# A change to a kernel

A Trainium2 kernel in raw Bass. Each change is traced through the code before it is run; then its result is given, and at the end why.

## The inputs

From the reference program:

~~~python
D_MODEL = 1024
BATCH = 1
SEQ = 1024
DEPTH = 1
DEC_BATCH = 8
DEC_SEQ = 1
PAST_LEN = 2048
PAGE_SIZE = 128
HEAD_DIM = 64
N_HEADS_SB = 8
SB_WIDTH = N_HEADS_SB * HEAD_DIM
SB_BLOCK = 128
SB_BIAS_INIT = -6.0
DIL_CONFIGS = ((128, 1), (512, 4), (2048, 16))
N_DIL_GROUPS = len(DIL_CONFIGS)
HEADS_PER_GROUP = 4
DIL_GROUP_WIDTH = HEADS_PER_GROUP * HEAD_DIM
DIL_WIDTH = N_DIL_GROUPS * DIL_GROUP_WIDTH
IN_SPLITS = (SB_WIDTH,) * 3 + (DIL_WIDTH,) * 3 + (D_MODEL,) * 2
IN_WIDTH = sum(IN_SPLITS)
ROPE_THETA = 10000.0
RMS_EPS = 1e-6
N_EXPERTS = 64
N_EXPERT_GROUPS = 8
TOPK_GROUPS = 4
TOP_K = 8
D_EXPERT = 256
D_SHARED = 256
ROUTED_SCALE = 2.5
MOE_BLOCK_PROMPT = 128
MOE_BLOCK_SAMPLE = 8
kernel_name = 'hybrid_stickbreak_dilated_moe_step'
F32 = jnp.float32
_drawn_inputs = setup_inputs
def setup_inputs(seed: int = 0) -> dict:
    key = jax.random.key(seed)
    ks = iter(jax.random.split(key, 32))
    def nrm(shape, scale=1.0):
        return jax.random.normal(next(ks), shape, jnp.float32) * scale
    def gain(shape):
        return 1.0 + nrm(shape, 0.02)
    n_pages = PAST_LEN // PAGE_SIZE
    n_used = DEC_BATCH * n_pages
    n_pool = n_used + max(1, n_used // 4)
    inp = {}
    inp['x_prompt'] = nrm((BATCH, SEQ, D_MODEL))
    inp['x_sample'] = nrm((DEC_BATCH, DEC_SEQ, D_MODEL))
    inp['cache_sb_kv'] = nrm((DEPTH, n_pool, PAGE_SIZE, 2, N_HEADS_SB, HEAD_DIM))
    inp['page_table'] = jax.random.permutation(next(ks), n_pool)[:n_used].reshape(DEC_BATCH, n_pages).astype(jnp.int32)
    for g, (win, _) in enumerate(DIL_CONFIGS):
        inp['cache_win%d_kv' % g] = nrm((DEPTH, DEC_BATCH, min(win, PAST_LEN), 2, HEADS_PER_GROUP, HEAD_DIM))
    inp['norm1_g'] = gain((DEPTH, D_MODEL))
    inp['w_in'] = nrm((DEPTH, D_MODEL, IN_WIDTH), D_MODEL ** -0.5)
    inp['qn_g'] = gain((DEPTH, HEAD_DIM))
    inp['kn_g'] = gain((DEPTH, HEAD_DIM))
    inp['sb_bias'] = SB_BIAS_INIT + nrm((DEPTH, N_HEADS_SB), 0.1)
    inp['w_br_a'] = nrm((DEPTH, SB_WIDTH, D_MODEL), SB_WIDTH ** -0.5)
    inp['w_br_b'] = nrm((DEPTH, DIL_GROUP_WIDTH, D_MODEL), DIL_GROUP_WIDTH ** -0.5)
    inp['w_out'] = nrm((DEPTH, D_MODEL, D_MODEL), D_MODEL ** -0.5)
    inp['norm2_g'] = gain((DEPTH, D_MODEL))
    inp['w_router'] = nrm((DEPTH, D_MODEL, N_EXPERTS), D_MODEL ** -0.5)
    inp['router_bias'] = nrm((DEPTH, N_EXPERTS), 0.01)
    inp['w_e_gate'] = nrm((DEPTH, N_EXPERTS, D_MODEL, D_EXPERT), D_MODEL ** -0.5)
    inp['w_e_up'] = nrm((DEPTH, N_EXPERTS, D_MODEL, D_EXPERT), D_MODEL ** -0.5)
    inp['w_e_down'] = nrm((DEPTH, N_EXPERTS, D_EXPERT, D_MODEL), D_EXPERT ** -0.5)
    inp['w_s_gate'] = nrm((DEPTH, D_MODEL, D_SHARED), D_MODEL ** -0.5)
    inp['w_s_up'] = nrm((DEPTH, D_MODEL, D_SHARED), D_MODEL ** -0.5)
    inp['w_s_down'] = nrm((DEPTH, D_SHARED, D_MODEL), D_SHARED ** -0.5)
    return inp
def setup_inputs(seed=0):
    import zlib
    import numpy as np
    out = dict(_drawn_inputs(seed))
    spreads = {}
    factors = {'qn_g': 3.554, 'kn_g': 3.178}
    for name, (base, spread) in spreads.items():
        noise = np.random.default_rng([zlib.crc32(name.encode()), seed]).standard_normal(out[name].shape)
        drawn = base * np.exp(spread * noise) if base else spread * noise
        out[name] = __import__('jax').numpy.asarray(drawn.astype(out[name].dtype))
    for name, factor in factors.items():
        out[name] = (out[name] * factor).astype(out[name].dtype)
    return out
~~~

## The kernel

This version passes the check below. Parts that the changes do not touch are left out, as marked.

~~~python
import math
from contextlib import ExitStack
import numpy as np
import concourse.bass as bass
from concourse import mybir
ALU = mybir.AluOpType
ACT = mybir.ActivationFunctionType
F32 = mybir.dt.float32
F32R = mybir.dt.float32r
I32 = mybir.dt.int32
AX_X = mybir.AxisListType.X
P = 128
D = 1024
S = 1024
NS = 8
T = S + NS
NT = S // P + 1
PAST = 2048
PAGE = 128
NPAGES = PAST // PAGE
HD = 64
SBH = 8
SBW = SBH * HD
WIN = (128, 512, 2048)
DIL = (1, 4, 16)
NG = 3
GH = 4
GW = GH * HD
DW = NG * GW
KC = D // P
E = 64
EG = 8
PER = E // EG
TOPG = 4
TOPK = 8
DE = 256
BLK = 160
QT = 4
TURN = 2
NBLK = -(-((T * TOPK + E * (BLK - 1)) // BLK) // TURN) * TURN
SLOTS = NBLK * BLK
EPS = 1e-6
BIG = 1e30
def rows_of(t):
    return P if t < NT - 1 else NS
ORDER = (0, 1, 2, 6, 7, 3, 4, 5)
def plan_projection():
    items = []
    for n in ORDER:
        width = 512 if n < 7 else 256
        for t in range(NT):
            items.append(dict(n=n, t=t, w=width, normed=3 <= n <= 5,
                              turned=n in (0, 1, 3, 4, 5) and t < NT - 1))
    return items
TURN_BASE = {0: 0, 1: 4, 3: 8, 4: 12, 5: 16}
def build(nc, a, o):
# ... lines 57 to 59 left out
    def dram(name, shape, dt=F32):
        return nc.dram_tensor(name, shape, dt).ap()
    scratch = dict(
# ... lines 63 to 70 left out
        sz=dram("sz_scratch", [P, NS * NPAGES * SBH]),
        h2=dram("h2_scratch", [T + BLK, D]),
        table=dram("table_scratch", [SLOTS, 2], I32),
        eb=dram("eb_scratch", [1, NBLK + 1], I32),
    )
    with ExitStack() as ctx:
        sb = lambda name, shape, dt=F32: ctx.enter_context(nc.sbuf_tensor(name, shape, dt))
        held = []
        def semaphore(name):
            held.append(nc.alloc_semaphore(name=name))
            return held[-1]
# ... lines 82 to 86 left out
        with ExitStack() as attention:
            turned = attention.enter_context(nc.sbuf_tensor("turned", [P, 20, S], F32))
            phase_project(nc, a, o, scratch, ident, turned)
            oT = attention.enter_context(nc.sbuf_tensor("oT", [P, SBH // 2, T], F32))
            odT = attention.enter_context(nc.sbuf_tensor("odT", [P, GW // P, T], F32))
# ... lines 92 to 101 left out
def phase_project(nc, a, o, sc, ident, turned):
# ... lines 103 to 105 left out
    NI = len(items)
    NSTAGE = 4
    w_view = a["w_in"][0].rearrange("(p c) n -> p c n", c=KC)
    NK = len(ORDER)
    RING = 9
    GP = 4
    NPC = NPAGES // GP
    NKB = 2
    NCH = NS * NPC
# ... lines 115 to 117 left out
    with ExitStack() as ctx:
        sb = lambda name, shape, dt=F32: ctx.enter_context(nc.sbuf_tensor(name, shape, dt))
        sem = sc["semaphore"]
# ... lines 121 to 148 left out
        pP = ctx.enter_context(nc.psum_tensor("pP", [P, 4, 512], F32))
        pH = ctx.enter_context(nc.psum_tensor("pH", [P, D], F32))
        pT = ctx.enter_context(nc.psum_tensor("pT", [P, 2, 512], F32))
# ... lines 152 to 186 left out
        def width_of(u):
            return 512 if ORDER[u // KC] < 7 else 256
        def rawT(t):
            return raw[:, t % 2, :].rearrange("p (c t) -> p c t", t=P)[:, :, :rows_of(t)]
        def w_raw(u):
            return wraw[:, u % KC, :width_of(u)]
        def w_hi(u):
            return wring[:, u % RING, 0, :width_of(u)]
        def w_lo(u):
            return wring[:, u % RING, 1, :width_of(u)]
# ... lines 197 to 221 left out
        with nc.Block() as block:
            @block.sync
            def _(sp):
                def load_x(t):
                    m = rows_of(t)
                    src = a["x_prompt"][0, t * P:t * P + P] if t < NT - 1 else a["x_sample"][:, 0]
                    sp.dma_start(xin[:m, t % 2, :], src).then_inc(x_in[t % 2], 16)
                def load_keys(n):
                    s, c = divmod(n, NPC)
                    if n >= NKB:
                        sp.wait_ge(s_prod_ready, n - NKB + 1)
                    if c == 0:
                        sp.dma_start(q[:, s % 2, :], sc["samp"][s:s + 1, 0:SBW].broadcast_to([P, SBW])).then_inc(q_in[s % 2], 16)
                    for j in range(GP):
                        pg = sp.value_load(pages[0:1, n * GP + j:n * GP + j + 1], min_val=0, max_val=n_pool - 1)
                        sp.dma_start(kbuf[:, n % NKB, j, :], pool_kv[bass.ds(pg, 1), :, 0, :].rearrange("n p d -> (n p) d")).then_inc(k_in[n % NKB], 16)
                load_x(0)
                sp.dma_start(gain[:, :], a["norm1_g"].broadcast_to([P, D])).then_inc(gain_in, 16)
# ... lines 240 to 282 left out
                def low_w(u):
                    pool.wait_ge(w_hi_ready, u + 1)
                    pool.tensor_tensor(w_lo(u), w_raw(u), w_hi(u).bitcast(F32), ALU.subtract).then_inc(w_lo_ready, 1)
# ... lines 286 to 302 left out
                def load_w(u):
                    if u >= KC:
                        act.wait_ge(w_lo_ready, u - KC + 1)
                    c0 = ORDER[u // KC] * 512
                    act.dma_start(w_raw(u), w_view[:, u % KC, c0:c0 + width_of(u)]).then_inc(w_in[u % KC], 16)
                def split_w(u):
                    act.wait_ge(w_in[u % KC], 16 * (u // KC + 1))
                    if u >= RING:
                        k, c = divmod(u - RING, KC)
                        if c == KC - 1:
                            act.wait_ge(p_ready, NT * (k + 1))
                        else:
                            act.wait_ge(w_used, (KC - 1) * k + c + 1)
                    act.activation(w_hi(u), w_raw(u), ACT.Copy).then_inc(w_hi_ready, 1)
                def square(t):
                    m = rows_of(t)
                    act.wait_ge(x_in[t % 2], 16 * (t // 2 + 1))
                    act.activation(junk[:m, :], xin[:m, t % 2, :], ACT.Square, accum_out=ss[:m, t:t + 1]).then_inc(ss_ready, 1)
                    act.wait_ge(ss_ready, t + 1)
                    act.activation(rms[:m, t:t + 1], ss[:m, t:t + 1], ACT.Sqrt, scale=1.0 / D, bias=eps[:m, :]).then_inc(rms_ready, 1)
                def take_hT(t):
                    m = rows_of(t)
                    act.wait_ge(hT_psum, t + 1)
                    if t >= 2:
                        act.wait_ge(ht_out[t % 2], 16 * (t // 2))
                        act.wait_ge(lo_ready, t - 1)
                    act.activation(rawT(t), pH[:, :].rearrange("p (c t) -> p c t", t=P)[:, :, :m], ACT.Copy).then_inc(raw_ready, 1)
                    act.wait_ge(raw_ready, t + 1)
                    act.activation(hT_hi[:, :, t * P:t * P + m], rawT(t), ACT.Copy).then_inc(hi_ready, 1)
# ... lines 332 to 384 left out
            def _(dve):
                steps = [0]
                def chain(ins):
                    steps[0] += 1
                    ins.then_inc(dve_step, 1)
                    dve.wait_ge(dve_step, steps[0])
                def scale_x(t):
                    m = rows_of(t)
                    r = rstd[:m, t:t + 1]
                    dve.wait_ge(rms_ready, t + 1)
                    chain(dve.reciprocal(r, rms[:m, t:t + 1]))
                    if t >= 2:
                        dve.wait_ge(hT_psum, t - 1)
                    dve.scalar_tensor_tensor(h[:m, t % 2, :], xin[:m, t % 2, :], r, gain[:m, :], ALU.mult, ALU.mult).then_inc(h_ready, 1)
                def take_low(t):
                    m = rows_of(t)
                    dve.wait_ge(hi_ready, t + 1)
                    dve.tensor_tensor(hT_lo[:, :, t * P:t * P + m], rawT(t),
                                      hT_hi[:, :, t * P:t * P + m].bitcast(F32), ALU.subtract).then_inc(lo_ready, 1)
                def norm(i):
# ... lines 405 to 419 left out
                    A = ropeA[:m, :].rearrange("p (h a d) -> p h a d", a=2, d=32)
                    B = ropeB[:m, :].rearrange("p (h a d) -> p h a d", a=2, d=32)
# ... lines 422 to 428 left out
                def score_keys(n):
                    s, c = divmod(n, NPC)
                    if c == 0:
                        dve.wait_ge(q_in[s % 2], 16 * (s // 2 + 1))
                    dve.wait_ge(k_in[n % NKB], 16 * GP * (n // NKB + 1))
                    if n:
                        dve.wait_ge(s_score_ready, n)
                    dve.tensor_tensor(prod, kbuf[:, n % NKB], q[:, s % 2, :].unsqueeze(1).broadcast_to([P, GP, SBW]),
                                      ALU.mult).then_inc(s_prod_ready, 1)
                    dve.wait_ge(s_prod_ready, n + 1)
                    dve.tensor_reduce(s_z[:, s, c * GP:(c + 1) * GP, :].rearrange("p a h -> p (a h)"),
                                      prod.rearrange("p a (h d) -> p (a h) d", d=HD), AX_X, ALU.add).then_inc(s_score_ready, 1)
# ... lines 441 to 458 left out
            def _(pe):
                def turn_h(t):
                    m = rows_of(t)
                    pe.wait_ge(h_ready, t + 1)
                    if t >= 1:
                        pe.wait_ge(raw_ready, t)
                    hv = h[:m, t % 2, :].rearrange("p (q c) -> p c q", c=KC)
                    for c in range(KC):
                        last = pe.transpose(pH[:, c * P:c * P + m], hv[:, c, :], ident[:m, :m])
                    last.then_inc(hT_psum, 1)
# ... lines 469 to 471 left out
                for i in range(NI + 2):
                    if i < NI:
# ... lines 474 to 479 left out
                        for c in range(KC):
                            u = i // NT * KC + c
                            if t == 0:
                                pe.wait_ge(w_lo_ready, u + 1)
                            hi, lo = hT_hi[:, c, t * P:t * P + m], hT_lo[:, c, t * P:t * P + m]
                            pe.matmul(pP[:m, i % 4, :w], hi, w_hi(u), start=(c == 0), stop=False)
                            pe.matmul(pP[:m, i % 4, :w], hi, w_lo(u), start=False, stop=False)
                            last = pe.matmul(pP[:m, i % 4, :w], lo, w_hi(u), start=False, stop=(c == KC - 1))
                            if c == KC - 1:
                                last.then_inc(p_ready, 1)
                            elif t == NT - 1:
                                last.then_inc(w_used, 1)
                    if i + 2 < NT:
                        turn_h(i + 2)
                    j = i - 2
                    if j >= 0 and items[j]["turned"]:
                        if items[j]["normed"]:
                            pe.wait_ge(normed, n_normed[j + 1])
                        else:
                            pe.wait_ge(stage_ready, j + 1)
                        if n_turned[j] >= 2:
                            pe.wait_ge(turn_copied, n_turned[j] - 1)
                        for c in range(4):
                            last = pe.transpose(pT[:, n_turned[j] % 2, c * P:(c + 1) * P],
                                                stage[:, j % NSTAGE, c * P:(c + 1) * P], ident[:, :])
                        last.then_inc(turn_psum, 1)
def phase_stick(nc, a, o, sc, ident, turned, oT):
    QC = 512
    R = 2
    RZ = 3
    items = []
    for hp in range(SBH // 2):
        for c in range(S // QC):
            top = (c + 1) * QC // P - 1
            for kb in range(top, -1, -1):
                off = max(0, kb * P - c * QC)
                items.append(dict(hp=hp, c=c, kb=kb, off=off, first=kb == top, last=kb == 0, diag=kb * P >= c * QC,
                                  prev=min(QC, off + P) if kb * P >= c * QC else 0))
    NI = len(items)
    n_diag = [sum(x["diag"] for x in items[:i]) for i in range(NI + 1)]
    GP = 4
    NPC = NPAGES // GP
    NVB = 4
    L = 5
    LOW, LN, SOFT, SUMS, LOGIT, PROB = 1, 2, 3, 4, 5, 6
    VALUES = [6, 7, 8, 9]
    FOLD, GATHER = VALUES[-1] + 1, VALUES[-1] + 2
    HH = SBH // 2
    HW = HH * HD
    TICKS = max(NI + 5, (NS - 1) * L + GATHER + 1)
    def at(i, step):
        s, rest = divmod(i - step, L)
        return s if rest == 0 and 0 <= s < NS else None
    pool_kv = a["cache_sb_kv"][0].rearrange("n p a h d -> n p a (h d)")
    n_pool = pool_kv.shape[0]
    with ExitStack() as ctx:
        sb = lambda name, shape, dt=F32: ctx.enter_context(nc.sbuf_tensor(name, shape, dt))
        sem = sc["semaphore"]
        v = sb("v_rows", [P, S // P, SBW])
        bias = sb("bias", [P, SBH])
        ntri = sb("ntri", [P, P])
        nones = sb("nones", [P, P])
        before = sb("before", [P, P])
        low = sb("low", [P, R, 2, QC])
        soft = sb("soft", [P, R, 2, QC])
        later = sb("later", [P, 2, 2, QC])
        prob = sb("prob", [P, R, 2, QC])
        spare = turned[:, 8:, :].rearrange("p a b -> p (a b)")
        vbuf = sb("vbuf", [P, NVB, GP, SBW])
        pages = sb("pages2", [1, NS * NPAGES], I32)
# ... lines 550 to 559 left out
        pZ = ctx.enter_context(nc.psum_tensor("pZ", [P, RZ, 2, QC], F32))
        pO = ctx.enter_context(nc.psum_tensor("pO", [P, QC], F32))
        pS = ctx.enter_context(nc.psum_tensor("pS", [P, 512], F32))
# ... lines 563 to 566 left out
        v_in = sem("p_v_in")
        z_ready = sem("p_z_ready")
# ... lines 569 to 598 left out
        with nc.Block() as block:
            @block.sync
            def _(sp):
# ... lines 602 to 609 left out
                for m in range(NS * NPC):
                    if m >= NVB:
                        sp.wait_ge(s_v_used, m - NVB + 1)
                    for j in range(GP):
                        pg = sp.value_load(pages[0:1, m * GP + j:m * GP + j + 1], min_val=0, max_val=n_pool - 1)
                        sp.dma_start(vbuf[:, m % NVB, j, :], pool_kv[bass.ds(pg, 1), :, 1, :].rearrange("n p d -> (n p) d")).then_inc(vs_in[m % NVB], 16)
            @block.vector
            def _(dve):
# ... lines 618 to 623 left out
                for i in range(-1, TICKS):
                    j = i - 1
                    if 0 <= j < NI:
# ... lines 627 to 631 left out
                        for par in range(2):
                            last = dve.scalar_tensor_tensor(soft[:, j % R, par, off:], pZ[:, j % RZ, par, off:], bias[:, h + par:h + par + 1],
                                                            low[:, j % R, par, off:], ALU.add, ALU.max)
                        last.then_inc(soft_ready, 1)
                    j = i - 3
                    if 0 <= j < NI and items[j]["last"]:
                        it = items[j]
                        dve.wait_ge(pv_done, j + 1)
                        dve.tensor_copy(oT[:, it["hp"], it["c"] * QC:(it["c"] + 1) * QC], pO[:, :]).then_inc(out_copied, 1)
                    j = i + 1
                    if j < NI:
# ... lines 643 to 646 left out
                        for par in range(2):
                            last = dve.tensor_scalar(low[:, j % R, par, off:], pZ[:, j % RZ, par, off:], bias[:, h + par:h + par + 1], 30.0,
                                                     ALU.add, ALU.min)
                        last.then_inc(low_ready, 1)
# ... lines 651 to 684 left out
            def _(pool):
# ... lines 686 to 693 left out
                for i in range(TICKS):
                    if i < NI:
# ... lines 696 to 707 left out
                        if prev > off:
                            last = pool.tensor_copy(dst[:, :, off:prev], s_[:, :, off:prev])
                        if prev < QC:
                            pool.wait_ge(later_ready, i)
                            last = pool.tensor_tensor(dst[:, :, prev:], old[:, :, prev:], s_[:, :, prev:], ALU.add)
# ... lines 713 to 733 left out
            def _(act):
# ... lines 735 to 737 left out
                for i in range(-1, TICKS):
                    j = i - 2
                    if 0 <= j < NI:
# ... lines 741 to 744 left out
                        for par in range(2):
                            last = act.activation(prob[:, j % R, par, off:], pZ[:, j % RZ, par, off:], ACT.Exp, bias=bias[:, h + par:h + par + 1])
                        last.then_inc(prob_ready, 1)
                    if 0 <= i < NI:
# ... lines 749 to 769 left out
            def _(pe):
# ... lines 771 to 773 left out
                for i in range(-1, TICKS):
                    j = i - 3
                    if 0 <= j < NI:
# ... lines 777 to 779 left out
                        if it["diag"]:
                            pe.wait_ge(prob_masked, n_diag[j + 1])
                        n = it["hp"] * (S // QC) + it["c"]
                        if it["first"] and n:
                            pe.wait_ge(out_copied, n)
# ... lines 785 to 789 left out
                    if j < NI:
                        it = items[j]
                        if j >= RZ:
                            pe.wait_ge(prob_ready, j - RZ + 1)
                        for par in range(2):
                            b = 64 * par
                            last = pe.matmul(pZ[:, j % RZ, par, it["off"]:], turned[b:b + 64, 4 + it["hp"], it["kb"] * P:(it["kb"] + 1) * P],
                                             turned[b:b + 64, it["hp"], it["c"] * QC + it["off"]:(it["c"] + 1) * QC],
                                             start=True, stop=True, skip_group_check=True)
                        last.then_inc(z_ready, 1)
                    j = i - 1
                    if 0 <= j < NI:
# ... lines 802 to 806 left out
                        for par in range(2):
                            last = pe.matmul(pZ[:, j % RZ, par, off:], ntri[:, :], soft[:, j % R, par, off:], start=False, stop=True, skip_group_check=True)
                        if not it["first"] and prev < QC:
                            pe.wait_ge(later_ready, j)
                            for par in range(2):
                                last = pe.matmul(pZ[:, j % RZ, par, prev:], nones[:, :], later[:, 1 - it["kb"] % 2, par, prev:],
                                                 start=False, stop=True, skip_group_check=True)
                        last.then_inc(sums_ready, 1)
                    s = at(i, GATHER)
# ... lines 816 to 821 left out
                    for c in range(NPC):
                        s = at(i, VALUES[c])
                        if s is not None:
                            m = s * NPC + c
# ... lines 826 to 837 left out
                    if s is not None:
# ... lines 839 to 841 left out
                        pe.wait_ge(s_after_ready, s + 1)
                        pe.matmul(s_sums, ntri[:, :], s_soft[:, s % 2, :NPAGES, :].rearrange("p a h -> p (a h)"), start=True, stop=False)
                        last = pe.matmul(s_sums, nones[:, :], s_after[:, :, :].rearrange("p a h -> p (a h)"), start=False, stop=True)
                        last.then_inc(s_sums_ready, 1)
def phase_sample_window(nc, a, o, sc, ident):
    NR = NS * NG * GH
    caches = (a["cache_win0_kv"], a["cache_win1_kv"], a["cache_win2_kv"])
    Q0, K0, V0 = 3 * SBW, 3 * SBW + DW, 3 * SBW + 2 * DW
    with ExitStack() as ctx:
        sb = lambda name, shape, dt=F32: ctx.enter_context(nc.sbuf_tensor(name, shape, dt))
        sem = sc["semaphore"]
# ... lines 853 to 866 left out
        pA = ctx.enter_context(nc.psum_tensor("pA_win", [P, 512], F32))
        pB = ctx.enter_context(nc.psum_tensor("pB_win", [P, 512], F32))
        pV = ctx.enter_context(nc.psum_tensor("pV_win", [P, 2, 512], F32))
# ... lines 870 to 913 left out
            def _(pool):
                pool.memset(em[:, :, :, :], 0.0).then_inc(em_zero, 1)
# ... lines 916 to 918 left out
                def chain(ins):
                    steps[0] += 1
                    ins.then_inc(step, 1)
                    dve.wait_ge(step, steps[0])
# ... lines 923 to 959 left out
            def _(act):
                act.wait_ge(nmax_ready, 1)
                act.activation(zt[:, :], zt[:, :], ACT.Exp, bias=nmax[:, :], accum_out=mde[:, 1:2]).then_inc(e_ready, 1)
# ... lines 963 to 977 left out
def phase_prompt_window(nc, a, o, sc, ident, turned, odT):
    STEP = [min(d, S // P) for d in DIL]
# ... lines 980 to 984 left out
    NI = len(items)
    PW = GW + 2 * GH
    PR = 4
    ER = 3
    def tokens(ap, it, first_block, blocks):
        v = ap.rearrange("p (l r) -> p r l", r=STEP[it["g"]])
        return v[:, it["r"], first_block * P:(first_block + blocks) * P]
    def token_rows(ap, it, block):
        v = ap.rearrange("(l r) n -> r l n", r=STEP[it["g"]])
        return v[it["r"], block * P:(block + 1) * P, :]
    with ExitStack() as ctx:
        sb = lambda name, shape, dt=F32: ctx.enter_context(nc.sbuf_tensor(name, shape, dt))
        sem = sc["semaphore"]
# ... lines 998 to 1011 left out
        pS = ctx.enter_context(nc.psum_tensor("pS_d", [P, 2, 2, GH // 2, 2 * P], F32))
        pT = ctx.enter_context(nc.psum_tensor("pT_d", [P, GH * 2 * P], F32))
        pO = ctx.enter_context(nc.psum_tensor("pO_d", [P, 2, 512], F32))
# ... lines 1015 to 1034 left out
        with nc.Block() as block:
            @block.sync
            def _(sp):
                sp.dma_start(band[:, :], a["band"]).then_inc(consts_in, 16)
                sp.dma_start(pairs[:, :], a["pairs"]).then_inc(consts_in, 16)
                for i in range(NI + 3):
                    if i < NI:
# ... lines 1042 to 1045 left out
                        for k in range(it["nk"]):
                            rows = token_rows(sc["dv"][:, g * GW:(g + 1) * GW], it, it["b"] - it["nk"] + 1 + k)
                            sp.dma_start(v[:, i % 3, k, :], rows).then_inc(v_in[i % 3], 16)
                    j = i - 3
                    if j >= 0:
# ... lines 1051 to 1137 left out
                def chain(ins):
                    steps[0] += 1
                    ins.then_inc(step, 1)
                    dve.wait_ge(step, steps[0])
# ... lines 1142 to 1186 left out
def phase_gate(nc, a, o, sc, turned, oT, odT):
    caches, win_s = (a["cache_win0_kv"], a["cache_win1_kv"], a["cache_win2_kv"]), (o[5], o[7], o[9])
    NC = T // 3
# ... lines 1190 to 1193 left out
    NI = KC * 3
    NU = 2 * KC
    RW = 3
    PIECES = ((0, 0, KC // 2), (0, KC // 2, KC), (1, 0, KC), (2, 0, KC))
    with ExitStack() as ctx:
        sb = lambda name, shape, dt=F32: ctx.enter_context(nc.sbuf_tensor(name, shape, dt))
        sem = sc["semaphore"]
# ... lines 1201 to 1211 left out
        pG = ctx.enter_context(nc.psum_tensor("pG", [P, 2, 4, 512], F32))
# ... lines 1213 to 1228 left out
                def load_w(m):
                    f, k = divmod(m, 2)
                    if m >= RW:
                        sp.wait_ge(w_lo_ready, m - RW + 1)
                    c0 = G0 + k * D + f * P
                    sp.dma_start(w_raw[:, m % RW], w_view[:, :, c0:c0 + P]).then_inc(w_in[m % RW], 16)
                def load_h(piece):
                    n, c0, c1 = PIECES[piece]
                    cols = slice(n * NC, (n + 1) * NC)
                    sp.dma_start(h_raw[:, n, c0:c1, :], sc["ht"].rearrange("p (c t) -> p c t", c=KC)[:, c0:c1, cols]).then_inc(h_in[piece], 16)
# ... lines 1239 to 1279 left out
                def split(m):
                    act.wait_ge(w_in[m % RW], 16 * (m // RW + 1))
                    if m >= RW:
                        act.wait_ge(gates_ready, 3 * ((m - RW) // 2) + 3)
                    act.activation(w_hi[:, m % RW], w_raw[:, m % RW], ACT.Copy).then_inc(w_hi_ready, 1)
                def split_h(piece):
                    n, c0, c1 = PIECES[piece]
                    act.wait_ge(h_in[piece], 16)
                    act.activation(hT_hi[:, c0:c1, n * NC:(n + 1) * NC], h_raw[:, n, c0:c1, :], ACT.Copy).then_inc(h_hi_ready, 1)
                def move_windows(s):
                    for g in range(NG):
                        src = caches[g][0, s].rearrange("w a h d -> (w a h d)")[2 * GW:]
                        dst = win_s[g][0, s].rearrange("w a h d -> (w a h d)")[:(WIN[g] - 1) * 2 * GW]
                        act.dma_start(dst.rearrange("(p n) -> p n", p=P), src.rearrange("(p n) -> p n", p=P)).then_inc(copies_out, 16)
# ... lines 1294 to 1315 left out
                def low(m):
                    dve.wait_ge(w_hi_ready, m + 1)
                    dve.tensor_tensor(w_lo[:, m % RW], w_raw[:, m % RW], w_hi[:, m % RW].bitcast(F32), ALU.subtract).then_inc(w_lo_ready, 1)
                def low_h(piece):
                    n, c0, c1 = PIECES[piece]
                    dve.wait_ge(h_hi_ready, piece + 1)
                    dve.tensor_tensor(hT_lo[:, c0:c1, n * NC:(n + 1) * NC], h_raw[:, n, c0:c1, :],
                                      hT_hi[:, c0:c1, n * NC:(n + 1) * NC].bitcast(F32), ALU.subtract).then_inc(h_lo_ready, 1)
# ... lines 1324 to 1341 left out
            def _(pool):
                for i in range(NI):
                    f, n = divmod(i, 3)
                    pool.wait_ge(half_ready, 2 * (i + 1))
                    pool.tensor_tensor(mixT[:, f, n * NC:(n + 1) * NC], half[:, i % 2, 0, :], half[:, i % 2, 1, :], ALU.add).then_inc(mix_ready, 1)
def phase_out(nc, a, o, sc, ident, turned, scores):
# ... lines 1348 to 1350 left out
    with ExitStack() as ctx:
        sb = lambda name, shape, dt=F32: ctx.enter_context(nc.sbuf_tensor(name, shape, dt))
        sem = sc["semaphore"]
# ... lines 1354 to 1357 left out
        x1 = sb("x1", [P, 2, D])
        h2 = sb("h2", [P, 2, D])
        junk = sb("junk2", [P, D])
        zero = sb("zero_row", [BLK // 5, D])
# ... lines 1362 to 1365 left out
        pY = ctx.enter_context(nc.psum_tensor("pY", [P, 2, D], F32))
        pT = ctx.enter_context(nc.psum_tensor("pT2", [P, D], F32))
        pR = ctx.enter_context(nc.psum_tensor("pR", [P, 2, 512], F32))
# ... lines 1369 to 1383 left out
        with nc.Block() as block:
            @block.sync
            def _(sp):
# ... lines 1387 to 1389 left out
                sp.wait_ge(set_up, 3)
                sp.dma_start(sc["h2"][T:, :].rearrange("(p n) d -> p n d", n=5), zero[:, :].unsqueeze(1).broadcast_to([BLK // 5, 5, D])).then_inc(zero_out, 16)
                sp.dma_start(sc["x2"][T:, :].rearrange("(p n) d -> p n d", n=5), zero[:, :].unsqueeze(1).broadcast_to([BLK // 5, 5, D])).then_inc(zero_out, 16)
                for t in range(NT + 1):
# ... lines 1394 to 1399 left out
                    if t >= 1:
# ... lines 1401 to 1403 left out
                        sp.dma_start(sc["x1"][u * P:u * P + m, :], x1[:m, u % 2, :]).then_inc(stored[u % 2], 16)
                        sp.dma_start(sc["h2"][u * P:u * P + m, :], h2[:m, u % 2, :]).then_inc(stored[u % 2], 16)
                for i in range(2):
                    sp.wait_ge(stored[i], 32 * len(range(i, NT, 2)))
                sp.wait_ge(zero_out, 32)
            @block.gpsimd
            def _(pool):
                pool.memset(eps[:, :], EPS).then_inc(set_up, 1)
                pool.memset(zero[:, :], 0.0).then_inc(set_up, 1)
                pool.memset(scores[:, :, :], 0.5).then_inc(set_up, 1)
            @block.tensor
            def _(pe):
                pe.wait_ge(w_in, 48)
                for t in range(NT + 2):
# ... lines 1418 to 1427 left out
                    if 0 <= u < NT:
# ... lines 1429 to 1432 left out
                        for c in range(KC):
                            last = pe.transpose(pT[:, c * P:c * P + m], h2[:m, u % 2, c * P:(c + 1) * P], ident[:m, :m])
                        last.then_inc(h2T_psum, 1)
                    u = t - 2
# ... lines 1437 to 1462 left out
            def _(dve):
                steps = [0]
                def chain(ins):
                    steps[0] += 1
                    ins.then_inc(step, 1)
                    dve.wait_ge(step, steps[0])
                dve.wait_ge(w_in, 48)
                for t in range(NT):
# ... lines 1471 to 1478 left out
                    if t >= 2:
                        dve.wait_ge(h2T_psum, t - 1)
                    by_chunk = lambda ap: ap.rearrange("p (q c) -> p q c", c=KC)
                    dve.scalar_tensor_tensor(h2[:m, t % 2, :].rearrange("p (c q) -> p q c", c=KC), by_chunk(x1[:m, t % 2, :]), rstd[:m, t:t + 1],
                                             by_chunk(gain[:m, :]), ALU.mult, ALU.mult).then_inc(h2_ready, 1)
def phase_route(nc, a, o, sc, ident, turned, scores, expert_row, slot_info):
    NC = T // 3
    NF = DE // P
    NGU = 3 * NF
    EARLY = NGU // 2
    h2T = turned[:, :, :].rearrange("p a b -> p (a b)")[:, :KC * T].rearrange("p (c t) -> p c t", c=KC)
    with ExitStack() as ctx:
        sb = lambda name, shape, dt=F32: ctx.enter_context(nc.sbuf_tensor(name, shape, dt))
        sem = sc["semaphore"]
        rbias = sb("rbias", [P, E])
        before = sb("before_r", [P, P])
        ones = sb("ones_r", [P, P])
        earlier = sb("earlier", [P, EG, EG])
# ... lines 1497 to 1536 left out
        pP = ctx.enter_context(nc.psum_tensor("pP_r", [P, 2, 512], F32))
        pC = ctx.enter_context(nc.psum_tensor("pC_r", [P, 512], F32))
        pT = ctx.enter_context(nc.psum_tensor("pT_r", [P, 512], F32))
# ... lines 1540 to 1546 left out
        pG = ctx.enter_context(nc.psum_tensor("pG_s", [P, 2, 2, 512], F32))
# ... lines 1548 to 1574 left out
        with nc.Block() as block:
# ... lines 1576 to 1608 left out
            def _(pool):
# ... lines 1610 to 1617 left out
                for t in range(NT):
                    m = rows_of(t)
                    pool.wait_ge(pairs_ready, t + 1)
                    for k in range(TOPK):
                        j = t * TOPK + k
                        pool.indirect_dma_start(sc["table"], bass.IndirectOffsetOnAxis(ap=dest[:m, j:j + 1], axis=0),
                                                pairs[:m, j, :], None).then_inc(scattered, 16)
            @block.scalar
            def _(act):
                for i in range(NGU):
                    act.wait_ge(gu_ready, i + 1)
                    if i >= 2:
                        if i - 2 < EARLY:
                            act.wait_ge(hid_ready, i - 1)
                        else:
                            act.wait_ge(hid_late, i - 1 - EARLY)
                    act.activation(silu[:, i % 2, :], pG[:, i % 2, 0, :NC], ACT.Silu)
                    act.activation(up[:, i % 2, :], pG[:, i % 2, 1, :NC], ACT.Copy).then_inc(silu_ready, 1)
            @block.tensor
            def _(pe):
                def gate_up(i):
                    n, f = divmod(i, NF)
                    if i >= 2:
                        pe.wait_ge(silu_ready, i - 1)
                    for k in range(2):
                        for c in range(KC):
                            last = pe.matmul(pG[:, i % 2, k, :NC], wgu[:, k, c, f * P:(f + 1) * P], h2T[:, c, n * NC:(n + 1) * NC],
                                             start=(c == 0), stop=(c == KC - 1))
                    last.then_inc(gu_ready, 1)
# ... lines 1647 to 1651 left out
                for t in range(NT):
                    out = pP[:, t // 8, (t % 8) * E:(t % 8 + 1) * E]
                    pe.matmul(out, before[:, :], mask[:, t, :], start=True, stop=False)
                    last = pe.matmul(out, ones[:, :], cum[:, t, :], start=False, stop=True)
                last = pe.matmul(pC[:, :E], ones[:, :], cum[:, NT, :], start=True, stop=True)
                last.then_inc(pos_ready, 1)
# ... lines 1658 to 1677 left out
            def _(dve):
                steps = [0]
                def chain(ins):
                    steps[0] += 1
                    ins.then_inc(step, 1)
                    dve.wait_ge(step, steps[0])
# ... lines 1684 to 1687 left out
                dve.wait_ge(consts_in, 8 * 16)
                bc = lambda ap, shape: ap.broadcast_to(shape)
                dve.tensor_copy(pairs[:, :, 0].rearrange("p (t k) -> p t k", k=TOPK), bc(tokid[:, :].unsqueeze(2), [P, NT, TOPK]))
                chain(dve.tensor_tensor(sel[:, :, :], scores[:, :, :], bc(rbias[:, :].unsqueeze(1), [P, NT, E]), ALU.add))
# ... lines 1692 to 1752 left out
                def late_hid(i):
                    n, f = divmod(i, NF)
                    dve.wait_ge(silu_ready, i + 1)
                    dve.tensor_tensor(hid[:, f, n * NC:(n + 1) * NC], silu[:, i % 2, :], up[:, i % 2, :], ALU.mult).then_inc(hid_late, 1)
# ... lines 1757 to 1773 left out
                chain(dve.tensor_copy(tablef[:, :], table[:, :, 0]))
                for q in range(QT):
                    dve.tensor_copy(tail_weight[:, q * (BLK - P):(q + 1) * (BLK - P)], slot_weight[:, P:])
                    last = dve.tensor_scalar(tail_rows[:, q * (BLK - P):(q + 1) * (BLK - P)], tablef[:, P:], float(QT), float(q), ALU.mult, ALU.add)
                last.then_inc(tablef_ready, 1)
                dve.wait_ge(table_psum, 1)
# ... lines 1780 to 1784 left out
def phase_experts(nc, a, o, sc, ident, expert_row, slot_info):
    U = TURN
    NF = DE // P
    TAIL = BLK - P
    QW = D // QT
    JC = KC // QT
    LAG = 2
    assert QT * TAIL == P
    h2_quarters = sc["h2"].rearrange("t (q n) -> (t q) n", q=QT)
    x2_quarters = sc["x2"].rearrange("t (q n) -> (t q) n", q=QT)
    w_views = [a[n][0].rearrange("e (p c) f -> e p (c f)", p=P) for n in ("w_e_gate", "w_e_up", "w_e_down")]
    with ExitStack() as ctx:
        sb = lambda name, shape, dt=F32: ctx.enter_context(nc.sbuf_tensor(name, shape, dt))
        sem = sc["semaphore"]
        w = sb("w_e", [P, 2, 3, KC * DE])
        whi = sb("w_e_hi", [P, 2, NF * D], F32R)
        wlo = sb("w_e_lo", [P, 2, NF * D], F32R)
        index = sb("index", [P, 2, 2], I32)
        target = sb("target", [P, 2, 4], I32)
        scale = target[:, :, :].bitcast(F32)
        rows = sb("rows", [P, 2, D])
        tail = sb("rows_tail", [P, 2, QW])
        xT = sb("xT", [P, 2, KC, BLK])
        silu = sb("silu_e", [P, NF, BLK])
        hid = sb("hid_e", [P, 2, NF, BLK])
        hhi = sb("hid_hi", [P, 2, NF, P], F32R)
        hlo = sb("hid_lo", [P, 2, NF, P], F32R)
        y = sb("y_e", [P, D])
        y_tail = sb("y_tail", [P, QW])
        pX = ctx.enter_context(nc.psum_tensor("pX", [P, 3, 512], F32))
        pG = ctx.enter_context(nc.psum_tensor("pG_e", [P, 2, 512], F32))
        pY = ctx.enter_context(nc.psum_tensor("pY_e", [P, D], F32))
        pQ = ctx.enter_context(nc.psum_tensor("pQ_e", [P, 512], F32))
        w_in = [[sem(f"e_w_in{k}{i}") for i in range(2)] for k in range(3)]
        rows_in = [sem(f"e_rows_in{i}") for i in range(2)]
        y_out = sem("e_y_out")
        index_ready = sem("e_index_ready")
        target_ready = sem("e_target_ready")
        x_psum = sem("e_x_psum")
        xT_ready = sem("e_xT_ready")
        whi_ready = sem("e_whi_ready")
        wlo_ready = sem("e_wlo_ready")
        gu_ready = sem("e_gu_ready")
        silu_ready = sem("e_silu_ready")
        hid_ready = sem("e_hid_ready")
        hhi_ready = sem("e_hhi_ready")
        hlo_ready = sem("e_hlo_ready")
        y_ready = sem("e_y_ready")
        y_copied = sem("e_y_copied")
        def seen(it, j, back):
            return not isinstance(it, int) or it * U + j >= back
        with nc.Block() as block:
            def load_last(eng):
                assert T * TOPK > 2 * U * BLK
                return eng.value_load(expert_row[0:1, NBLK:NBLK + 1], min_val=1, max_val=NBLK // U - 2) + 1
            @block.sync
            def _(sp):
                def body(it):
                    for j in range(U):
                        r = j % 2
                        e = sp.value_load(expert_row[0:1, bass.ds(it * U + j, 1)], min_val=0, max_val=E - 1)
                        for k in range(3):
                            if seen(it, j, 2):
                                sp.wait_ge(y_ready if k == 2 else gu_ready, it * U + (j - 1))
                            sp.dma_start(w[:, r, k, :], w_views[k][bass.ds(e, 1)].rearrange("e p n -> (e p) n")).then_inc(w_in[k][r], 16)
                body(0)
                with sp.Fori(1, load_last(sp) + 1) as it:
                    body(it)
            @block.gpsimd
            def _(pool):
                def gather(it, j):
                    r = j % 2
                    if seen(it, j, 2):
                        pool.wait_ge(x_psum, it * (3 * U) + 3 * (j - 1))
                    pool.tensor_copy(index[:, r, :], slot_info[:, bass.ds(it * U + j, 1), 0:2]).then_inc(index_ready, 1)
                    pool.wait_ge(index_ready, it * U + (j + 1))
                    pool.nop(nofuse=True)
                    pool.indirect_dma_start(rows[:, r, :], None, sc["h2"], bass.IndirectOffsetOnAxis(ap=index[:, r, 0:1], axis=0)).then_inc(rows_in[r], 16)
                    pool.indirect_dma_start(tail[:, r, :], None, h2_quarters, bass.IndirectOffsetOnAxis(ap=index[:, r, 1:2], axis=0)).then_inc(rows_in[r], 16)
                def aim(it, j):
                    pool.tensor_copy(target[:, j % 2, :], slot_info[:, bass.ds(it * U + j, 1), :]).then_inc(target_ready, 1)
                def scatter(it, j):
                    r = j % 2
                    pool.wait_ge(target_ready, it * U + (j + 1))
                    pool.wait_ge(y_copied, it * (2 * U) + 2 * (j + 1))
                    if seen(it, j, 1):
                        pool.wait_ge(y_out, it * (U * 32) + 32 * j)
                    pool.nop(nofuse=True)
                    pool.indirect_dma_start(sc["x2"], bass.IndirectOffsetOnAxis(ap=target[:, r, 0:1], axis=0), y[:, :], None,
                                            compute_op=ALU.add).then_inc(y_out, 16)
                    pool.indirect_dma_start(x2_quarters, bass.IndirectOffsetOnAxis(ap=target[:, r, 1:2], axis=0), y_tail[:, :], None,
                                            compute_op=ALU.add).then_inc(y_out, 16)
                def body(it, old):
                    for j in range(U):
                        gather(it, j)
                        if old is not None:
                            aim(old, j)
                            scatter(old, j)
                for it in range(LAG):
                    body(it, None)
                last = load_last(pool)
                with pool.Fori(LAG, last + 1) as it:
                    body(it, it - LAG)
                for n in range(LAG):
                    for j in range(U):
                        aim(last - (LAG - 1 - n), j)
                        scatter(last - (LAG - 1 - n), j)
                pool.wait_ge(y_out, last * (U * 32) + U * 32)
                pool.nop(nofuse=True)
            @block.tensor
            def _(pe):
                def turn_rows(it, j, q):
                    r = j % 2
                    if q == 0:
                        pe.wait_ge(rows_in[r], it * (U * 16) + 32 * (j // 2 + 1))
                    if seen(it, j, 1):
                        pe.wait_ge(xT_ready, it * (3 * U) + (3 * (j - 1) + q + 1))
                    if q < 2:
                        for c in range(4):
                            d0 = (4 * q + c) * P
                            last = pe.transpose(pX[:, q, c * P:(c + 1) * P], rows[:, r, d0:d0 + P], ident[:, :])
                    else:
                        for c in range(JC):
                            last = pe.transpose(pX[:, q, c * P:(c + 1) * P], tail[:, r, c * P:(c + 1) * P], ident[:, :])
                    last.then_inc(x_psum, 1)
                def gate_up(it, j, turn_next):
# ... lines 1911 to 1924 left out
                def down(it, j):
# ... lines 1926 to 1937 left out
                    for f in range(NF):
                        for q in range(QT):
                            last = pe.matmul(pQ[q * TAIL:(q + 1) * TAIL, :QW], hid[:, r, f, P:], w[:, r, 2, f * D + q * QW:f * D + (q + 1) * QW],
                                             start=(f == 0), stop=(f == NF - 1))
                    last.then_inc(y_ready, 1)
                def body(it, which):
                    for j in range(U):
                        gate_up(it, j, which != "last" or j < U - 1)
                        if which != "first" or j > 0:
                            down(it, j - 1)
# ... lines 1948 to 1957 left out
                def w_high(it, j):
                    r = j % 2
                    act.wait_ge(w_in[2][r], it * (U * 8) + 16 * (j // 2 + 1))
                    if seen(it, j, 2):
                        act.wait_ge(y_ready, it * U + (j - 1))
                    act.activation(whi[:, r, :], w[:, r, 2, :], ACT.Copy).then_inc(whi_ready, 1)
                def gate(it, j):
                    r = j % 2
                    act.wait_ge(gu_ready, it * U + (j + 1))
                    act.activation(silu[:, :, :].rearrange("p f t -> p (f t)"), pG[:, 0, :NF * BLK], ACT.Silu).then_inc(silu_ready, 1)
                def hid_high(it, j):
                    r = j % 2
                    act.wait_ge(hid_ready, it * U + (j + 1))
                    if seen(it, j, 2):
                        act.wait_ge(y_ready, it * U + (j - 1))
                    act.activation(hhi[:, r, :, :], hid[:, r, :, :P], ACT.Copy).then_inc(hhi_ready, 1)
                def put(it, j):
                    act.wait_ge(y_ready, it * U + (j + 1))
                    act.wait_ge(target_ready, it * U + (j + 1))
                    if seen(it, j, 1):
                        act.wait_ge(y_out, it * (U * 32) + 32 * j)
                    act.activation(y[:, :], pY[:, :], ACT.Copy, scale=scale[:, j % 2, 2:3]).then_inc(y_copied, 1)
                    act.activation(y_tail[:, :], pQ[:, :QW], ACT.Copy, scale=scale[:, j % 2, 3:4]).then_inc(y_copied, 1)
                def body(it, which):
                    for j in range(U):
                        w_high(it, j)
                        gate(it, j)
                        hid_high(it, j)
                        if which != "first" or j > 0:
                            put(it, j - 1)
# ... lines 1988 to 1993 left out
            def _(dve):
                def take_rows(it, j, q):
                    r = j % 2
                    dve.wait_ge(x_psum, it * (3 * U) + (3 * j + q + 1))
                    if seen(it, j, 2):
                        dve.wait_ge(gu_ready, it * U + (j - 1))
                    if q < 2:
                        dve.tensor_copy(xT[:, r, 4 * q:4 * q + 4, :P], pX[:, q, :].rearrange("p (c t) -> p c t", t=P)).then_inc(xT_ready, 1)
                    else:
                        dve.tensor_copy(xT[:, r, :, P:].rearrange("p (q c) t -> p q c t", c=JC),
                                        pX[:, q, :JC * P].rearrange("p (c q t) -> p q c t", c=JC, q=QT)).then_inc(xT_ready, 1)
                def w_low(it, j):
                    r = j % 2
                    dve.wait_ge(whi_ready, it * U + (j + 1))
                    if seen(it, j, 2):
                        dve.wait_ge(y_ready, it * U + (j - 1))
                    dve.tensor_tensor(wlo[:, r, :], w[:, r, 2, :], whi[:, r, :].bitcast(F32), ALU.subtract).then_inc(wlo_ready, 1)
                def gate(it, j):
                    r = j % 2
                    dve.wait_ge(silu_ready, it * U + (j + 1))
                    if seen(it, j, 2):
                        dve.wait_ge(y_ready, it * U + (j - 1))
                    dve.tensor_tensor(hid[:, r, :, :].rearrange("p f t -> p (f t)"), silu[:, :, :].rearrange("p f t -> p (f t)"),
                                      pG[:, 1, :NF * BLK], ALU.mult).then_inc(hid_ready, 1)
                    dve.wait_ge(hhi_ready, it * U + (j + 1))
                    dve.tensor_tensor(hlo[:, r, :, :], hid[:, r, :, :P], hhi[:, r, :, :].bitcast(F32), ALU.subtract).then_inc(hlo_ready, 1)
                def body(it, which):
                    for j in range(U):
                        ahead = which != "last" or j < U - 1
                        if ahead:
                            take_rows(it, j + 1, 0)
                        w_low(it, j)
                        if ahead:
                            take_rows(it, j + 1, 1)
                            take_rows(it, j + 1, 2)
                        gate(it, j)
# ... lines 2030 to 2036 left out
def phase_finish(nc, a, o, sc):
    sem = sc["semaphore"]
    copied = sem("c_copied")
    with nc.Block() as block:
        @block.sync
        def _(sp):
            sp.dma_start(o[0][0].rearrange("(p n) d -> p (n d)", p=P), sc["x2"][:S, :].rearrange("(p n) d -> p (n d)", p=P)).then_inc(copied, 16)
            sp.dma_start(o[1][:, 0], sc["x2"][S:T, :]).then_inc(copied, 16)
            sp.wait_ge(copied, 32)
_INS = ['x_prompt', 'x_sample', 'cache_sb_kv', 'page_table', 'cache_win0_kv', 'cache_win1_kv', 'cache_win2_kv',
        'norm1_g', 'w_in', 'qn_g', 'kn_g', 'sb_bias', 'w_br_a', 'w_br_b', 'w_out', 'norm2_g', 'w_router', 'router_bias',
        'w_e_gate', 'w_e_up', 'w_e_down', 'w_s_gate', 'w_s_up', 'w_s_down']
_OUTS = ([(1, S, D), (NS, 1, D), (1, 1, S, 2, SBH, HD), (1, NS, 1, 2, SBH, HD)]
# ... lines 2050 to 2078 left out
def kernel(**inputs):
    import concourse.bacc as _bacc
    from concourse.bass_utils import run_bass_kernel_spmd as _run
    nc = _bacc.Bacc("TRN2", target_bir_lowering=False, num_devices=1)
    arrays, a = {}, {}
    given = {name: np.ascontiguousarray(inputs[name]) for name in _INS}
    given.update(shape_constants())
    for name, arr in given.items():
        arrays[f"in_{name}"] = arr
        a[name] = nc.dram_tensor(f"in_{name}", arr.shape, mybir.dt.from_np(arr.dtype), kind="ExternalInput").ap()
    o = [nc.dram_tensor(f"out_{i}", shape, F32, kind="ExternalOutput").ap() for i, shape in enumerate(_OUTS)]
# ... lines 2090 to 2093 left out
~~~

## The check

Each version is built for the chip and then run in the instruction-level simulator with its race detector on. The run must end, and the outputs must be finite and agree with the reference within bounds. A version can fail by a data race, a semaphore race, a deadlock, NaN or inf, wrong values, a read of memory that it has not written, or a refusal by the build. The simulator fills memory that was never written with NaN and refuses most reads of bytes that still belong to an earlier tile.

## Change 1, to the kernel above

~~~diff
--- before.py
+++ after.py
@@ -504,9 +504,9 @@
                                                 stage[:, j % NSTAGE, c * P:(c + 1) * P], ident[:, :])
                         last.then_inc(turn_psum, 1)
 def phase_stick(nc, a, o, sc, ident, turned, oT):
-    QC = 512
-    R = 2
-    RZ = 3
+    QC = 256
+    R = 4
+    RZ = 6
     items = []
     for hp in range(SBH // 2):
         for c in range(S // QC):
@@ -520,9 +520,9 @@
     GP = 4
     NPC = NPAGES // GP
     NVB = 4
-    L = 5
+    L = 9
     LOW, LN, SOFT, SUMS, LOGIT, PROB = 1, 2, 3, 4, 5, 6
-    VALUES = [6, 7, 8, 9]
+    VALUES = [6, 8, 10, 12]
     FOLD, GATHER = VALUES[-1] + 1, VALUES[-1] + 2
     HH = SBH // 2
     HW = HH * HD
~~~

### Trace

1. Hunks.
- Hunk 1: QC 512→256, R 2→4, RZ 3→6. Touches `items`, NI, `n_diag`, SBUF `low`, `soft`, `prob`, `later`, PSUM `pZ` [P, RZ, 2, QC], `pO` [P, QC], slot indices `j % R` and `j % RZ`, and the wait `prob_ready >= j - RZ + 1`.
- Hunk 2: L 5→9, VALUES [6,7,8,9]→[6,8,10,12]. Touches FOLD, GATHER, TICKS, `at()` and the ticks of the sample steps.

2. Items. `S // QC` = 4, so top = 1, 3, 5, 7 and each hp has 2+4+6+8 = 20 items; NI = 80, formerly 4×(4+8) = 48. c=0: kb=1 has off=128, prev=256, first; kb=0 has off=0, prev=128, diag, last. c=3: kb=7 off=128, kb=6 off=0 prev=128, kb=5 prev=0. All slices stay inside 256 columns. `n = hp*(S // QC) + c` runs 0..15, and `out_copied` gets one increment per last item, 16 in all; the counts agree.

3. Space. `low`, `soft` and `prob` stay at R·2·QC·4 = 8192 bytes each; `later` halves. PSUM: `pZ` is 6·2·256·4 = 12288 bytes as before, `pO` drops to 1024 bytes, `pS` is 2048 bytes. The total of 15360 fits in 16384. Does `pS` stay bank-aligned? `pO` starts 12288 bytes after the start of `pZ`; if packed tightly, `pS` starts at 13312, mid-bank, and shares a bank with `pO`. The allocator's padding is not printed, so this stays open.

4. Bank layout of `pZ`. Before: slot r, par p at byte (2r+p)·2048, one bank per par. After: byte (2r+p)·1024, so slot r is bank r, with par 0 in bytes 0–1023 and par 1 in bytes 1024–2047. Both outputs span 128 partitions, hence all four quadrants. Two heads' accumulators now share a bank × quadrant.

5. Writes per item j on TensorE:
- `pe.matmul(pZ[:, j % RZ, par, it["off"]:], turned[b:b + 64, ...], ..., start=True, stop=True, skip_group_check=True)` for par 0, then par 1.
- Two ticks later: `pe.matmul(pZ[:, j % RZ, par, off:], ntri, soft, start=False, ...)`, and then the `nones`/`later` matmuls with `start=False`. These must add onto the scores.

6. Do the written-bits survive? The Trainium skill page "PSUM — Partial Sum Buffer" states that a `first_mm` matmul clears the bits over the whole 2 KiB bank on the written quadrants, and that a matmul without it overwrites where the bit is clear, with no error raised. Item 0, bank 0: par 0 clears the bank and sets columns 128–255. Par 1 clears the bank again and sets columns 384–511; par 0's data remains with its bits clear. The reads for `low` and `soft` see correct scores. The `ntri` matmul then overwrites par 0 and adds for par 1. Item 1, bank 1, off=0: same pattern; `nones` adds on columns 128–255, over a par 0 value already without the score. Item 79 (slot 79 % 6 = 1) is the same. Matmuls start and complete in program order on TensorE, so this happens on every schedule. `act.activation(prob..., pZ[..., par, off:], ACT.Exp, bias=...)` then lacks q·k for every even head; the argument is a negative sum plus a bias near −6, so results are finite but wrong in `oT`.

7. Row tiles. The two score matmuls take operands from partitions 0–63 and 64–127 (`b = 64 * par`), so they are different row tiles, back to back, with no wait or increment between them, and now write one bank × quadrant. The same page says row tiles cannot access one bank together, that software must synchronise them, and that such a pair raised the collision error at 4 or more columns. These write 128 or 256 columns. This is met at item 0, tick −1, two ticks before the overwrite in step 6. Formerly the pair went to banks 2r and 2r+1.

8. Cross-engine readers. VectorE (`low`, `soft`) and ScalarE (`prob`) each handle both pars of a slot before `last.then_inc`, so the hand-over is per slot, now per bank. Slot reuse waits `prob_ready >= j - 5`, the item that last held the slot. Closed by that wait.

9. Sample schedule. FOLD = 13, GATHER = 14, TICKS = max(85, 7·9+15 = 78) = 85, so sample 7 finishes at tick 77. With L = 9, samples two apart are 18 ticks apart, longer than a 14-tick life, so the `s % 2` buffers overlap less. `vbuf` waits `s_v_used >= m - NVB + 1`, consumed in m order (ticks 6, 8, 10, 12, 15, …). The waits of these steps are left out.

10. Forecast. Two faults follow from `pZ` folding both pars into one bank. The unsynchronised row-tile pair of step 7 is issued first and on every item; it counts as a PSUM bank conflict and is expected to be reported first. If it goes unreported, the overwrite of step 6 is certain and gives finite wrong values. A pass is very unlikely.

Verdict before the run: it fails with a data race (chance of passing: 3 in 100).

### Result

The version failed with a data race.

~~~text
PsumBankConflict: PSUM bank conflict (core 0): PE WRITE(pZ) and the earlier PE WRITE(pZ) both use PSUM bank 0, partitions 0-31, and nothing orders them: the earlier instruction is PE instruction #2453 and engine PE is only synchronized with PE instructions through #2452. PSUM collision: two Tensor Engine matmuls from different row tiles (stationary operands at SBUF partitions 0 and 64, tiling mode 64x128) write the same PSUM bank quadrant (partitions 0-127 and 0-127) without ordering. The PE array runs different row tiles of one tiling mode concurrently; on trn2 this is NRT error 1004 (PSUM_COLLISION) at 4 or more fp32 columns per matmul and silently wrong sums at 1-2 columns.
Prior Instruction I-11821 :  PE Matmult wait:S[p_v_in]>=16 out=[dt.float32@pZ_set+128:[[3072, 128], [1, 128]]] in=[dt.float32@turned_set+128:[[20480, 64], [1, 128]], dt.float32@turned_set+4224:[[20480, 64], [1, 128]]] start_tensor_calc=True stop_tensor_calc=True tile_size=(64, 128) tile_position=(0, 0) 
Current Instruction I-11822 :  PE Matmult out=[dt.float32@pZ_set+384:[[3072, 128], [1, 128]]] in=[dt.float32@turned_set+1310848:[[20480, 64], [1, 128]], dt.float32@turned_set+1314944:[[20480, 64], [1, 128]]] start_tensor_calc=True stop_tensor_calc=True tile_size=(64, 128) tile_position=(64, 0)  update:S[p_z_ready]++1
~~~

## Trying a fix

Step 7 found this fault: instructions I-11821 and I-11822 are item 0's score pair, stationary operands at partitions 0 and 64, writing `pZ` elements 128 and 384 of bank 0. Each half needs its own bank, which also cures step 6; six banks hold only `RZ = 3`. `pO` gets a full bank too.

~~~diff
--- before.py
+++ after.py
@@ -507,5 +507,5 @@
     QC = 256
     R = 4
-    RZ = 6
+    RZ = 3
     items = []
     for hp in range(SBH // 2):
@@ -558,6 +558,6 @@
         in_half = sb("in_half", [P, 2])
         s_part = spare[:, :2 * HW].rearrange("p (n d) -> p n d", n=2)
-        pZ = ctx.enter_context(nc.psum_tensor("pZ", [P, RZ, 2, QC], F32))
-        pO = ctx.enter_context(nc.psum_tensor("pO", [P, QC], F32))
+        pZ = ctx.enter_context(nc.psum_tensor("pZ", [P, RZ, 2, 512], F32))[:, :, :, :QC]
+        pO = ctx.enter_context(nc.psum_tensor("pO", [P, 512], F32))[:, :QC]
         pS = ctx.enter_context(nc.psum_tensor("pS", [P, 512], F32))
         s_sums = pS[:, :NPAGES * SBH]
~~~

Each slot and parity now owns one bank, so row tiles never meet and neither `start=True` clears the other's bits. Six banks for `pZ`, one for `pO` and one for `pS` fill all eight. `QC`, `R` and the sample schedule stay. The main risk is hidden: with `L = 9`, sample sums now fall beside the fold of the previous sample in `pS`, under waits that are left out. A pass is more likely than not. Chance of passing: 66 in 100.

The patched version failed with a data race.

~~~text
PsumBankConflict: PSUM bank conflict (core 0): DVE READ(pS) and the earlier PE WRITE(pS) both use PSUM bank 7, partitions 0-31, and nothing orders them: the earlier instruction is PE instruction #2584 and engine DVE is only synchronized with PE instructions through #2580. Two engines may not access one 2048-byte PSUM bank within the same 32-partition quadrant at the same time, reads included and whether or not their bytes overlap (here partitions 0-127 on PE and 0-127 on DVE): the bank is one single-ported RAM per partition and the hardware does not arbitrate. On trn2 the NEFF runs to completion and NRT reports TRAINIUM_NC_ERROR_TYPE_PSUM_COLLISION (NRT_EXEC_COMPLETED_WITH_ERR, code 1004), a colliding read can return corrupted data and a colliding Activation or DVE write is mostly dropped; measured for every pairing of a PE write, an Activation read or write and a DVE read or write in one block, clean across quadrants and across banks. Order the two with a semaphore wait, or put them on different banks. (neuron-cc's scheduler fences such pairs, in a pass concourse does not run; Tile 
~~~

### A second try, on top of the first

The first conflict is gone; the sample schedule that it hid now fails. DVE reads `pS`, bank 7, beside PE instruction #2584, knowing PE only through #2580; the message is cut at its end. `L = 9` sets it off: `SUMS` of sample s+1 runs at 9 + 4 = 13, the tick of `FOLD` of sample s, and `GATHER`, tick 14, meets the next `LOGIT`, 9 + 5. Likely DVE folds after only that tick's `z_ready`, signalled before PE reaches `s_sums`. Before, 5 + 4 put `SUMS` on the last `VALUES` tick, one before `FOLD` and `LOGIT`, with `GATHER` on the next `VALUES[0]`. A repair must restore these meetings: 8 + 4 = 12, 8 + 5 = 13, 8 + 6 = 14. `L = 8` does so and keeps the spread `VALUES`; the waits involved are mostly left out.

~~~diff
--- before.py
+++ after.py
@@ -521,5 +521,5 @@
     NPC = NPAGES // GP
     NVB = 4
-    L = 9
+    L = 8
     LOW, LN, SOFT, SUMS, LOGIT, PROB = 1, 2, 3, 4, 5, 6
     VALUES = [6, 8, 10, 12]
~~~

TensorE then writes `pS` on ticks 4, 6, 0 and 2 modulo 8, while `LOGIT` and `FOLD` likely read it on 5, so item traffic of neighbouring ticks orders them as before. Samples end at tick 70, while items still run to tick 82. Two samples apart are 16 ticks, beyond the 14-tick life, so the `s % 2` buffers hold. A left-out wait tied to consecutive `VALUES` ticks is the remaining risk; a pass is likely. Chance of passing: 80 in 100.

The patched version passed the check.

The run confirms that no bank conflict remains and the values agree; the patched version was not run on a chip. The patch cures both faults. It gives up the six slots of `pZ` and one tick of sample spacing; `QC`, `R` and `VALUES` stay. That the reported read is the one of `FOLD`, and that it follows only `z_ready`, were guesses at left-out lines; the order of `pS` at `L = 8` also rests on waits that are left out. The second try says too much in that a repair must restore the old meetings: it must only order TensorE's writes of `pS` against VectorE's reads, by other ticks or by a wait, or put the two on different banks. The hunk on `pO` was not tested alone.

## Why change 1 failed

The deciding rule is in the message and in the Trainium skill page "PSUM — Partial Sum Buffer": different row tiles of one tiling mode may not write one bank × quadrant together, and software must order them. Before the change, `QC = 512` gave each par 2048 bytes, a bank of its own.

The second fault falls under that page's rule for two engines: an access of VectorE and a write of TensorE to one bank × quadrant need an order, whichever bytes they touch. Before the change, `L = 5` put these uses of `pS` on different ticks, which the waits of the items likely ordered.

A chip would be harmed: at 128 columns per matmul, page and message both give collision error 1004 for the row-tile pair; the second message gives the same code.

The trace in hindsight. Step 7 decided the first failure, on the bank layout of step 4. The result settles step 10's doubt: the row-tile pair is reported, before any value comparison. Step 6's overwrite of par 0 was not seen in a run; it follows from the same skill page, and the patched version lacks it because each par owns its bank.

Step 9 checked buffer lifetimes and left the waits open, but did not compare the ticks on which TensorE and VectorE use `pS`; the second fault lay there, and step 10 did not forecast it. Step 3's question on the alignment of `pS` stays open for the failing version, since the patch pads `pO` to a full bank.

To carry over. When a change shrinks the last dimension of a PSUM tensor below 512 fp32, recompute which slices now share a 2 KiB bank. Check whether unordered matmuls from different row tiles land in one bank × quadrant, and whether a `start=True` there clears the bits of a group that is still to be added to. When a change moves steps of a software pipeline, recompute modulo the period which engines use one bank × quadrant on the same tick, and check that a wait orders them.
